# A change to a kernel

A Trainium2 kernel in Tile for eight cores. Each change is traced through the code before it is run; then its result is given, and at the end why.

## The inputs

From the reference program:

~~~python
D_MODEL = 1024
BATCH = 1
SEQ = 512
DEPTH = 2
N_EVEN = (DEPTH + 1) // 2
N_ODD = DEPTH // 2
EPS = 1e-6
S5_WIDTH = D_MODEL // 2
S5_GROUP = 16
S5_GROUPS = S5_WIDTH // S5_GROUP
S5_STATE = 64
DT_MIN = 1e-3
DT_MAX = 1e-1
SWA_HEADS = 8
SWA_HEAD_DIM = 64
SWA_WIDTH = SWA_HEADS * SWA_HEAD_DIM
DILATED_CONFIGS = ((128, 1), (512, 4), (2048, 16))
SWA_BLOCK = 128
ROPE_THETA = 10000.0
EVEN_IN = S5_WIDTH + 3 * SWA_WIDTH
EVEN_MIX = S5_WIDTH + SWA_WIDTH
MLSTM_HEADS = 8
MLSTM_HEAD_DIM = D_MODEL // MLSTM_HEADS
MLSTM_WIDTH = MLSTM_HEADS * MLSTM_HEAD_DIM
MLSTM_CHUNK = 64
CONV_WIDTH = 4
ODD_IN = 4 * MLSTM_WIDTH + 2 * MLSTM_HEADS
MLP_HIDDEN = 4 * D_MODEL
kernel_name = 'hybrid_s5_dilated_swa_mlstm_trunk'
~~~

The reference program's inputs, by name, type and shape, before any split over the cores:

~~~text
x: bfloat16 [1, 512, 1024]
norm_mix_g: bfloat16 [2, 1024]
norm_mlp_g: bfloat16 [2, 1024]
mlp_w1: bfloat16 [2, 1024, 4096]
mlp_w2: bfloat16 [2, 4096, 1024]
ev_w_in: bfloat16 [1, 1024, 2048]
s5_a_re: bfloat16 [1, 32, 64]
s5_a_im: bfloat16 [1, 32, 64]
s5_log_dt: bfloat16 [1, 32]
s5_b_re: bfloat16 [1, 32, 64, 16]
s5_b_im: bfloat16 [1, 32, 64, 16]
s5_c_re: bfloat16 [1, 32, 16, 64]
s5_c_im: bfloat16 [1, 32, 16, 64]
s5_d: bfloat16 [1, 512]
s5_w_glu: bfloat16 [1, 512, 512]
swa_q_g: bfloat16 [1, 64]
swa_k_g: bfloat16 [1, 64]
ev_w_out: bfloat16 [1, 1024, 1024]
od_w_in: bfloat16 [1, 1024, 4112]
od_b_gates: bfloat16 [1, 16]
od_conv_w: bfloat16 [1, 4, 2048]
od_conv_b: bfloat16 [1, 2048]
od_head_g: bfloat16 [1, 1024]
od_w_out: bfloat16 [1, 1024, 1024]
~~~

## The kernel

This version passes the check below. Parts that the changes do not touch are left out, as marked.

~~~python
import math
import numpy as np
import ml_dtypes
import concourse.bass as bass
from concourse import mybir
ALL = ("core_a", "core_b", "hbm")
AF = mybir.ActivationFunctionType
OP = mybir.AluOpType
F32 = mybir.dt.float32
BF = mybir.dt.bfloat16
AX = mybir.AxisListType
GROUPS = [list(range(8))]
EPS = 1e-6
# ... lines 14 to 20 stand in the diff
        "mlp_w2": (None, ALL, None),
        "s5_a_re": (None, ALL, None),
        "s5_a_im": (None, ALL, None),
# ... lines 24 to 32 left out
def _tables():
    ident = np.eye(128)
    p = np.arange(128)[:, None]
    j = np.arange(512)[None, :]
    mult = lambda d: ((d >= 0) & (d <= 128)) * 1.0 + ((d >= 0) & (d % 4 == 0)) * 1.0 + ((d >= 0) & (d % 16 == 0)) * 1.0
    mb = np.where(mult(p - (j - 384)) > 0, 0.0, -1e30)
    f = np.arange(128)[None, :]
    ctr = np.concatenate([mult(128 * (3 - m) + f - p) for m in range(4)], axis=1)
# ... lines 41 to 49 left out
    tb = np.concatenate([ident, rot, blk], axis=1).astype(ml_dtypes.bfloat16)
    tm = np.concatenate([mb, ctr], axis=1).astype(ml_dtypes.bfloat16)
    um = np.where(f < p, 1e30, 0.0)
    idx = np.concatenate([np.arange(9), 8.0 * np.arange(1, 65)])[None, :] * np.ones((128, 1))
    ti = np.concatenate([um, idx], axis=1).astype(np.float32)
    tf = np.concatenate([np.cos(ang), np.sin(ang)], axis=1).astype(np.float32)
    return tb, tm, ti, tf
def kernel(tc, ins, outs):
    nc = tc.nc
    out = outs[0]
    V, S, G, T, SY = nc.vector, nc.scalar, nc.gpsimd, nc.tensor, nc.sync
# ... lines 61 to 66 left out
    with tc.sbuf_pool(name="sb", bufs=1) as sb, tc.psum_pool(name="pp", bufs=1) as pp:
        cnt = [0]
        PERS = ("ye",)
        cur = [sb]
        def open_pool(name):
# ... lines 72 to 78 stand in the diff
                return sb.tile(shape, dt, name=f"{nm}{cnt[0]}", tag=nm, bufs=SHARED[nm])
            pool = sb if nm in PERS else cur[0]
            return pool.tile(shape, dt, name=f"{nm}{cnt[0]}")
        def ps(shape=(128, 512), dt=F32, tag="ps", bufs=8):
            cnt[0] += 1
            return pp.tile(list(shape), dt, name=f"ps{cnt[0]}", tag=tag, bufs=bufs)
        ev = open_pool("ev")
        xt = st([128, 4, 1024], BF, "xt")
        for t in range(4):
            SY.dma_start(out=xt[:, t, :], in_=ins["x"][0, t * 128:(t + 1) * 128, :])
        tb = sb.tile([128, tbl_b.shape[1]], BF, name="tb")
        S.dma_start(out=tb[:], in_=tb_d[:, :])
        prm = st([16, 128], BF, "prm")
# ... lines 92 to 95 left out
        S.dma_start(out=prma[0:2, :], in_=rows(flat("s5_a_re")))
        S.dma_start(out=prma[2:4, :], in_=rows(flat("s5_a_im")))
        idt = sb.tile([128, tbl_i.shape[1]], F32, name="idt")
        S.dma_start(out=idt[:], in_=ti_d[:, :])
        ldt = st([128, 2], BF, "ldt")
        for g in range(2):
            src = ins["s5_log_dt"][0, :].rearrange("(j g) -> g j", g=2)[g:g + 1, :]
            G.dma_start(out=ldt[g * 64:(g + 1) * 64, :], in_=src.broadcast_to([64, 2]))
        G.dma_start(out=prm[0:16, :], in_=rows(ins["norm_mix_g"][:, :].flatten()))
# ... lines 105 to 110 left out
        G.dma_start(out=prm2[27:28, 0:64], in_=ins["swa_q_g"][0:1, :])
        G.dma_start(out=prm2[27:28, 64:128], in_=ins["swa_k_g"][0:1, :])
        for h in range(2):
            G.dma_start(out=prm2[28:29, h * 64:(h + 1) * 64], in_=ins["s5_d"][0:1, :])
        win = st([128, 8, 256], BF, "win")
# ... lines 116 to 118 left out
        SY.dma_start(out=prm2[0:16, :], in_=rows(ins["norm_mlp_g"][:, :].flatten()))
        SY.dma_start(out=prm2[16:17, :], in_=ins["od_head_g"][0:1, :])
# ... lines 121 to 124 left out
        SY.dma_start(out=tf[:], in_=tf_d[:, :])
        tm = st([128, tbl_m.shape[1]], BF, "tm")
        SY.dma_start(out=tm[:], in_=tm_d[:, :])
        xo = st([64, 1024], BF, "xo")
        SY.dma_start(out=xo[:], in_=ins["x"][0, bass.ds(pid * 64, 64), :])
        ident, rot0, blk64 = tb[:, 0:128], tb[:, 128:256], tb[:, 256:384]
        maskb, ctr = tm[:, 0:512], tm[:, 512:1024].rearrange("p (m f) -> p m f", m=4)
        cosr, sinr = tf[:, 0:512], tf[:, 512:1024]
        um, idx = idt[:, 0:128], idt[:, 128:201]
        DEP = mybir.DependencyInfo(mybir.DependencyClass.Sync, mybir.DependencyReason.DATA)
        chain = []
        def load(o, i, after=None, depth=3):
# ... lines 137 to 148 left out
        def load_w1(l, after):
            w1 = st([128, 8, 512], BF, "w1_")
# ... lines 151 to 153 left out
        def load_w2(l, after):
            w2 = st([128, 4, 1024], BF, "w2_")
# ... lines 156 to 158 left out
        prT = sb.tile([128, 20], F32, name="prT")
# ... lines 160 to 172 left out
        def coll(o, i, **kw):
            with tc.collective(replica_groups=GROUPS, shared_outs=[o], sems=1) as cc:
                (recv,) = cc.sems
                inc = cc.remote_dma_broadcast_einops(o, i, remote_sem=recv, **kw)
                cc.wait_inc(recv, inc, acquire=[o])
# ... lines 178 to 181 left out
        def table(after, name="natural_log_exp_and_others"):
            t = nc.scalar.preload_act_table_set(name)
            if after is not None:
                tc.add_manual_dep(t.ins, after.ins.name, NOSYNC, reason="table order")
            return t
        def rms(xT, power):
            sq = st([128, 8, 64], BF, "sq")
            S.activation(out=sq[:], in_=xT[:], func=AF.Square)
            p = ps((128, 64))
            for k in range(8):
                T.matmul(p[:], ones[:], sq[:, k, :], start=(k == 0), stop=(k == 7))
            ln = st([128, 64], F32, "ln")
            S.activation(out=ln[:], in_=p[:], func=AF.Ln, scale=1.0 / 1024, bias=epsb[:])
            r = st([128, 64], F32, "r")
            S.activation(out=r[:], in_=ln[:], func=AF.Exp, scale=power)
            return r
        def warm(n):
            p = ps()
            for _ in range(n):
                T.matmul(p[:, 0:384], ident, tb[:], start=True, stop=True)
        def bcast(cc, sem, o, i, **kw):
            return cc.remote_dma_broadcast_einops(o, i, remote_sem=sem, **kw)
        def xa_set():
            return [st([128, 8, b - a, 64], BF, f"xa{b - a}") for a, b in PIECES]
        def block(outs_, sems):
            return tc.collective(replica_groups=GROUPS, shared_outs=outs_, sems=sems)
        PAT_X = dict(repeat="R p b f -> S p R b f")
        PAT_Y = dict(rearrange="R p S f -> S p R f")
        def rhs(xa, k):
            for i, (a, b) in enumerate(PIECES):
                if a <= k < b:
                    return xa[i][:, :, k - a, :]
        def v8(p):
            return p.rearrange("p (r f) -> p r f", r=8)
# ... lines 216 to 221 stand in the diff
        V.memset(dd[:], 0.0)
        xaT = st([128, 4, 8, 128], BF, "xaT")
        def cmul(E, orr, oi, a_r, a_i, b_r, b_i, shape, neg_im=False):
            t = [st(shape, F32, "cmg" if E is G else "cm") for _ in range(4)]
# ... lines 226 to 230 left out
            if neg_im:
                E.tensor_add(t[2][:], t[2][:], t[3][:])
                E.tensor_scalar(out=oi, in0=t[2][:], scalar1=-1.0, scalar2=0.0, op0=OP.mult, op1=OP.add)
            else:
                E.tensor_add(oi, t[2][:], t[3][:])
        def x_transpose(t):
            p = ps((128, 8, 128), BF)
            for k in range(8):
                T.transpose(p[:, k, :], xt[:, t, k * 128:(k + 1) * 128], ident)
            return p
        def x_evac(t, p):
            V.tensor_copy(out=xaT[:, t], in_=p[:])
        def gram(t):
            for k in range(8):
                T.matmul(gr[:, t, :], xaT[:, t, k, :], xaT[:, t, k, :], start=(k == 0), stop=(k == 7))
        manual = tc.manual_schedule(engines=MAN)
# ... lines 247 to 253 stand in the diff
        pprm = ps((128, 64), BF)
        T.transpose(pprm[:, 0:4], prma[:], ident[0:4, 0:4])
        x_evac(0, p0)
        V.tensor_copy(out=prT[:, 0:4], in_=pprm[:, 0:4])
        a32 = st([128, 3, 2], F32, "a32")
        V.tensor_copy(out=a32[:, 0:2, :], in_=prT[:, 0:4].rearrange("p (a j) -> p a j", a=2))
# ... lines 260 to 274 stand in the diff
        th = st([128, 2], F32, "th")
        V.scalar_tensor_tensor(out=th[:], in0=a32[:, 1, :], scalar=1.0 / (2 * math.pi), in1=dt[:], op0=OP.mult, op1=OP.mult)
        ex = st([128, 2, 9], F32, "ex")
        for j in range(2):
            S.activation(out=ex[:, j, :], in_=idx[:, 0:9], func=AF.Exp, scale=ar[:, j:j + 1])
        table(None, SIN_SET)
        ph = st([128, 2, 2, 73], F32, "ph")
        for j in range(2):
            V.tensor_scalar(out=ph[:, 0, j, :], in0=idx, scalar1=th[:, j:j + 1], scalar2=None, op0=OP.mult)
        V.tensor_scalar(out=ph[:, 1], in0=ph[:, 0], scalar1=0.25, scalar2=None, op0=OP.add)
        rd = st([128, 2, 2, 73], F32, "rd")
        MAGIC = 12582912.0
        V.tensor_scalar(out=rd[:], in0=ph[:], scalar1=MAGIC, scalar2=MAGIC, op0=OP.add, op1=OP.subtract)
        V.tensor_sub(ph[:], ph[:], rd[:])
# ... lines 289 to 299 stand in the diff
        for h in range(2):
            G.tensor_tensor(out=wuv[:, 4 * h:4 * h + 4], in0=win[:, 4 * h:4 * h + 4, 128:256], in1=gbf0[:, 4 * h:4 * h + 4].unsqueeze(2).broadcast_to([128, 4, 128]), op=OP.mult)
        gram(0)
        gram(1)
        pc = ps((128, 2, 64), BF)
        for i in range(2):
            T.transpose(pc[:, i, :], craw[:, i].rearrange("p a b -> p (a b)"), ident[0:64, 0:64])
# ... lines 307 to 312 stand in the diff
        V.tensor_mul(lp[:, 1], ex[:], sc[:, 0, :, 0:9])
        gram(2)
        gram(3)
        rho = st([128, 2, 2, 64], F32, "rho")
# ... lines 317 to 325 stand in the diff
        k3, k4 = st([128, 2], F32, "k3"), st([128, 2], F32, "k4")
        V.tensor_mul(k1[:], li, a32[:, 1, :])
        V.tensor_mul(k3[:], li, a32[:, 0, :])
        V.tensor_mul(k0[:], lr1[:], a32[:, 0, :])
        V.tensor_mul(k4[:], lr1[:], a32[:, 1, :])
        V.tensor_add(kr[:], k0[:], k1[:])
        V.tensor_sub(ki[:], k3[:], k4[:])
        V.tensor_mul(kr[:], kr[:], k2[:])
        V.tensor_mul(ki[:], ki[:], k2[:])
        bb = st([128, 2, 2, 16], F32, "bb")
        bc2 = lambda a: a.unsqueeze(2).broadcast_to([128, 2, 16])
# ... lines 337 to 344 stand in the diff
            h = slice(g * 64, (g + 1) * 64)
            for j in range(2):
# ... lines 347 to 354 stand in the diff
        for k in range(4):
            m0 = T.matmul(v4(pu[:]), wuv[:, k, :], xaT[:, :, k, :], start=(k == 0), stop=False)
        prb = ps()
        T.matmul(prb[:], on32[:], gm[:].rearrange("p t f -> p (t f)"), start=True, stop=True)
        rb0t = st([128, 512], F32, "rb0t")
# ... lines 360 to 365 stand in the diff
            for k in range(a, b):
                E.scalar_tensor_tensor(out=wlo[:, k], in0=win[:, k, 0:128], scalar=gmix[0][:, k:k + 1], in1=whi[:, k], op0=OP.mult, op1=OP.subtract)
        wst = st([64, 2, 2, 8, 128], BF, "wst")
        uv = st([128, 512], BF, "uv")
        wlo = st([128, 8, 128], BF, "wlo")
        pk = ps()
        pq = ps()
        for k in range(8):
            T.matmul(v4(pq[:]), whi[:, k, :], xaT[:, :, k, :], start=(k == 0), stop=False)
        pws = {}
        V.tensor_mul(uv[:], pu[:], rb0)
        for n, (i, j) in enumerate(((0, 0), (1, 0), (0, 1), (1, 1))):
            pws[i, j] = ps((64, 8, 128), BF)
            for l in range(8):
                T.transpose(pws[i, j][:, l, :], xbd[:, i, j, 7 - l, :], ident)
            if n % 2 == 0:
# ... lines 382 to 388 stand in the diff
        load_wout(wout_e, ins["ev_w_out"][0, :, :], 2, m0)
        w1_0 = load_w1(0, m0)
        w2_0 = load_w2(0, m0)
        pprm2 = ps((128, 64), BF)
        T.transpose(pprm2[:, 0:29], prm2[:], ident[0:29, 0:29])
        V.tensor_copy(out=pr2[:], in_=pprm2[:, 0:29])
        gmlp = [pr2[:, 0:8], pr2[:, 8:16]]
        for i in range(2):
            V.tensor_copy(out=rho[:, i], in_=ex[:, :, 8:9].broadcast_to([128, 2, 64]))
        V.memset(rho[:, :, :, 0:1], 0.0)
        V.tensor_scalar(out=dd[0:64, :], in0=ident[0:64, 0:64], scalar1=pr2[0:64, 28:29], scalar2=None, op0=OP.mult)
        g32 = st([128, 1], F32, "g32")
        V.tensor_copy(out=g32[64:128, :], in_=pr2[64:128, 27:28])
        V.tensor_scalar(out=g32[0:64, :], in0=pr2[0:64, 27:28], scalar1=0.125, scalar2=None, op0=OP.mult)
        cosg = cosr
# ... lines 404 to 409 stand in the diff
            for j in range(2):
                for l in range(8):
                    T.matmul(pvs[:, i, j, :], wst[:, i, j, l, :], u3[0:64, :, l], start=(l == 0), stop=(l == 7))
        for lag in range(8):
            o = pk[0:64, lag * 64:(lag + 1) * 64]
            n = 0
            for i in range(2):
                for j in range(2):
                    n += 1
                    T.matmul(o, xbd[:, i, j, lag, :], clb[:, i, j, 0, :], start=(n == 1), stop=(n == 4 and lag > 0))
            if lag == 0:
                T.matmul(o, dd[:], ident[:, 0:64], start=False, stop=True)
        kall = st([64, 8, 64], BF, "kall")
        S.activation(out=kall[:], in_=pk[0:64].rearrange("p (l c) -> p l c", l=8), func=AF.Copy)
        for k in range(8):
            T.matmul(v4(pq[:]), wlo[:, k, :], xaT[:, :, k, :], start=False, stop=(k == 7))
        pv = ps((128, 4, 128), BF)
        for t in range(4):
            T.transpose(pv[:, t, :], uv[:, t * 128:(t + 1) * 128], ident)
        S.activation(out=va[:, :, 64:128], in_=pv[:, :, 64:128], func=AF.Copy)
        rc = rotc.unsqueeze(1).broadcast_to([128, 2, 2, 64])
        rsn = rots.unsqueeze(1).broadcast_to([128, 2, 2, 64])
        ma, mb_, vm, zz = (st([128, 2, 2, 64], F32, "s5t") for _ in range(4))
# ... lines 433 to 437 left out
        V.tensor_tensor_scan(out=fl(zz[:]), data0=fl(rho[:]), data1=fl(vm[:]), initial=0.0, op0=OP.mult, op1=OP.add)
# ... lines 439 to 447 left out
        S.activation(out=qsq[:], in_=qk[:], func=AF.Square)
        pr = ps()
        T.matmul(pr[:], rotg[:], qk[:], start=True, stop=True)
        pm = ps()
        T.matmul(pm[:], blk64, qsq[:], start=True, stop=True)
        lnq = cur[0].tile([128, 512], F32, name="lnq", tag="f2", bufs=2)
        S.activation(out=lnq[:], in_=pm[:], func=AF.Ln, bias=epsb[:])
        rsq = lnq
        S.activation(out=rsq[:], in_=lnq[:], func=AF.Exp, scale=-0.5)
        t1 = st([128, 512], F32, "t1")
        V.tensor_mul(t1[:], qk[:], cosg)
        py = ps()
# ... lines 460 to 463 left out
        for l in range(8):
            for i in range(2):
                for j in range(2):
                    n += 1
                    T.matmul(py3[:, 1:64, l], clb[:, i, j, l + 1, :], ss[:, i, j, 0:63], start=False, stop=(n == 32), skip_group_check=True)
        t2 = cur[0].tile([128, 512], F32, name="t2", tag="f2", bufs=2)
# ... lines 470 to 475 left out
            V.tensor_mul(qT[:, c], t1[0:64, c], rsq[0:64, c])
            V.tensor_mul(kT[:, c], t1[64:128, c], rsq[64:128, c])
# ... lines 478 to 484 stand in the diff
            kn = (q + 1) * 128
            psc = ps()
            T.matmul(psc[:, 0:kn], qT[:, q * 128:kn], kT[:, 0:kn], start=True, stop=False)
            T.matmul(psc[:, 0:kn], ident, maskb[:, 384 - 128 * q:512], start=False, stop=True)
            V.tensor_reduce(out=negm[:, q:q + 1], in_=psc[:, 0:kn], axis=AX.X, op=OP.max, negate=True)
# ... lines 490 to 537 stand in the diff
        for k in range(8):
            T.transpose(pt0[:, k, :], xo[:, k * 128:(k + 1) * 128], ident[0:64, 0:64])
        warm(4)
        V.tensor_copy(out=x0T[:], in_=pt0[:])
        fold_gain(V, w1_0, gmlp[0])
        manual.__exit__(None, None, None)
        def out_proj(cc, sems, y, yr, w, xT, xa, keep=None):
            n = bcast(cc, sems[0], yr[:], y[:].rearrange("p (s f) -> p s f", s=8), **PAT_Y)
            cc.wait_inc(sems[0], n, acquire=[yr[:]])
            xn = st([128, 8, 64], F32, "xn")
            inc = []
            for i, (a, b) in enumerate(PIECES):
                p = ps((128, b - a, 64))
                for d in range(a, b):
                    for r in range(8):
                        T.matmul(p[:, d - a, :], w[:, r, d * 128:(d + 1) * 128], yr[:, r, :], start=(r == 0), stop=(r == 7))
                xs = st([128, b - a, 64], BF, f"xs{b - a}")
# ... lines 555 to 571 stand in the diff
                        if k + m == 0 and hook:
                            hook(mm)
# ... lines 574 to 587 stand in the diff
                pb = [ps() for _ in range(a, b)]
                if i == 0:
# ... lines 590 to 617 stand in the diff
        od = open_pool("od")
        owin = st([128, 8, 4, 128], BF, "owin")
        wg = st([128, 8, 2], BF, "wg")
        bg = st([128, 1], BF, "bg")
        def load_odd(mm):
            osrc = ins["od_w_in"][0, :, :].rearrange("(k p) c -> p k c", p=128)
            with nc.allow_non_contiguous_dma(reason="gate columns"):
                for i in range(2):
                    load(wg[:, :, i:i + 1], osrc[:, :, bass.ds(pid + 4096 + 8 * i, 1)], mm)
                    load(bg[i * 64:(i + 1) * 64, 0:1], ins["od_b_gates"][0:1, bass.ds(pid + 8 * i, 1)].broadcast_to([64, 1]))
# ... lines 628 to 634 left out
        r1_box = []
        def stat1():
            r1_box.append(rms(x1T, -1.0))
        def odd_constants():
            wgf = st([128, 8, 2], F32, "wgf")
            G.tensor_tensor(out=wgf[:], in0=wg[:], in1=gmix[1].unsqueeze(2).broadcast_to([128, 8, 2]), op=OP.mult)
            G.tensor_copy(out=wgr[:], in_=wgf[:].unsqueeze(3).broadcast_to([128, 8, 2, 64]))
            G.tensor_copy(out=bg32[:], in_=bg[:, 0:1])
            for i in range(2):
                for j in range(4):
                    G.tensor_scalar(out=cdg[:, i, j, :], in0=ident, scalar1=pr2[:, 17 + 5 * i + j:18 + 5 * i + j], scalar2=None, op0=OP.mult)
# ... lines 646 to 652 stand in the diff
        wg2 = wgr[:].rearrange("p k i c -> p k (i c)")
        ws = [wg2, owin[:, :, 0], owin[:, :, 1], owin[:, :, 2], owin[:, :, 3]]
        pj = []
        def inproj(m, a, b):
            for k in range(a, b):
                mm = T.matmul(v8(pj[m][:]), ws[m][:, k, :], rhs(xa2, k), start=(k == 0), stop=(k == 7))
            return mm
        red = {}
        sq2 = st([128, 8, 64], BF, "sq")
        def reduce_mm(rcv, i):
            a, b = PIECES[i]
            red[i] = ps((128, b - a, 64))
            for r in range(8):
                T.matmul(red[i][:], ident, rcv[i][:, r], start=(r == 0), stop=(r == 7))
        def scale_add(i, r1, xT, o):
            a, b = PIECES[i]
            t = st([128, b - a, 64], F32, "tt")
            V.tensor_mul(t[:], red[i][:], r1[:].unsqueeze(1).broadcast_to([128, b - a, 64]))
            V.tensor_add(o[:], t[:], xT[:, a:b, :])
            return t
        def keep_x2(i, t):
# ... lines 674 to 701 stand in the diff
            ln = st([128, 64], F32, "ln")
# ... lines 703 to 728 stand in the diff
        w2_1 = load_w2(1, mo)
        gt = st([128, 512], F32, "gt")
        V.tensor_mul(gt[:], pj[0][:], rb2)
        fa = st([64, 512], F32, "fa")
        S.activation(out=fa[:], in_=gt[64:128, :], func=AF.Abs, bias=bg32[64:128, :])
        S.activation(out=fa[:], in_=fa[:], func=AF.Exp, scale=-1.0)
        S.activation(out=fa[:], in_=fa[:], func=AF.Ln, bias=1.0)
        fm = st([64, 512], F32, "fm")
        V.tensor_scalar(out=fm[:], in0=gt[64:128, :], scalar1=bg32[64:128, :], scalar2=0.0, op0=OP.add, op1=OP.min)
        qps = []
        def qk_scale(i):
            qp = st([128, 515], BF, "qp")
            V.memset(qp[:, 0:3], 0.0)
            V.tensor_mul(qp[:, 3:515], pj[1 + i][:], rb2)
            qps.append(qp)
        def qk_conv(i):
            p = ps()
# ... lines 746 to 748 left out
            S.activation(out=o[:], in_=p[:], func=AF.Silu, bias=cb[i])
# ... lines 750 to 752 left out
        table(None, SIN_SET)
        inproj(3, 0, 3)
        qT_ = qk_conv(0)
# ... lines 756 to 761 stand in the diff
        ig = st([64, 512], F32, "ig")
        V.scalar_tensor_tensor(out=ig[:], in0=gt[0:64, :], scalar=bg32[0:64, :], in1=Fc[:], op0=OP.add, op1=OP.subtract)
        Mx = st([128, 512], F32, "Mx")
        V.tensor_tensor_scan(out=Mx[0:64], data0=ig[:], data1=ig[:], initial=0.0, op0=OP.max, op1=OP.max)
        pac = ps((128, 4))
# ... lines 767 to 787 stand in the diff
            S.activation(out=Dt[s][:, 128:512 - 128 * s], in_=Mx[:, 128 * (s + 1):512], func=AF.Exp, scale=-1.0, bias=acol[:, s:s + 1])
        for s in range(4):
            S.activation(out=Dt[s][:, 0:128], in_=Md[:, s, :], func=AF.Exp, scale=-1.0, bias=acol[:, s:s + 1])
        pss = []
        for s in range(4):
# ... lines 793 to 800 stand in the diff
            w = 512 - 128 * s
# ... lines 802 to 808 stand in the diff
        S.activation(out=em[:], in_=fmx[:], func=AF.Exp, scale=-2.0, bias=lneps[:])
        S.activation(out=og[:], in_=og[:], func=AF.Exp, scale=-1.0)
        ddn = st([128, 512], F32, "ddn")
        nsq = st([128, 512], BF, "nsq")
        tot = st([128, 512], F32, "tot")
        pms = ps()
        for s in range(4):
            w = 512 - 128 * s
            T.matmul(pn[:, s * 128:512], v2[:, s, :], pts[s][:, 0:w], start=(s == 0), stop=(s == 3), skip_group_check=True)
            T.matmul(pd[:, s * 128:512], ones[:], pts[s][:, 0:w], start=(s == 0), stop=(s == 3), skip_group_check=True)
        y2 = st([128, 512], BF, "ye")
        HV = (slice(0, 256), slice(256, 512))
# ... lines 821 to 829 stand in the diff
        for c in HV:
            V.scalar_tensor_tensor(out=og[:, c], in0=pn[:, c], scalar=pr2[:, 16:17], in1=og[:, c], op0=OP.mult, op1=OP.mult)
        for c in HV:
            V.tensor_mul(y2[:, c], og[:, c], tot[:, c])
        warm(6)
        fold_gain(V, w1_1, gmlp[1])
        od.__exit__(None, None, None)
# ... lines 837 to 858 stand in the diff
            scale_add(i, r3_box[0], x3T, xs)
            p = ps((64, b - a, 128), BF)
            for d in range(b - a):
                T.transpose(p[:, d, :], xs[:, d, :], ident)
            xf = st([64, b - a, 128], BF, f"xf{b - a}")
# ... lines 864 to 881 stand in the diff
~~~

## The check

Each version is built for the chip and then run in the instruction-level simulator with its race detector on. The run must end, and the outputs must be finite and agree with the reference within bounds. A version can fail by a data race, a semaphore race, a deadlock, NaN or inf, wrong values, a read of memory that it has not written, or a refusal by the build. The simulator fills memory that was never written with NaN and refuses most reads of bytes that still belong to an earlier tile. Tile gives a tile its slot at its first write; tiles of one tag take their slots in the order in which the code first writes them, while other ready work may be reordered; a deadlock over slots is found when the kernel is built.

## Change 1, to the kernel above

~~~diff
--- before.py
+++ after.py
@@ -14,7 +14,8 @@
 TWO_PI = 6.283185
 SIN_SET = "silu_and_others"
 GELU_SET = "gelu_apprx_tanh_and_others"
-PIECES = ((0, 3), (3, 6), (6, 8))
+PIECES = ((0, 2), (2, 4), (4, 6), (6, 8))
+NP = len(PIECES)
 def input_shard_spec():
     return {
         "mlp_w1": (None, None, ALL),
@@ -72,7 +73,7 @@
             guard = tc.sbuf_pool(name=name, bufs=1, reuse_waits="tile")
             cur[0] = guard.__enter__()
             return guard
-        SHARED = {"xa3": 4, "xa2": 2, "snd3": 2, "snd2": 1, "rcv3": 2, "rcv2": 1, "xs3": 4, "xs2": 2, "xf3": 2, "xf2": 1, "yr": 1, "wout": 2, "rl": 2, "h": 4, "tt": 2, "sq": 1, "ln": 1, "r": 4, "xn": 2, "cm": 4, "cmg": 4, "w1_": 1, "w2_": 1}
+        SHARED = {"xa2": 8, "snd2": 3, "rcv2": 4, "xs2": 4, "xf2": 4, "yr": 1, "wout": 2, "rl": 2, "h": 4, "tt": 2, "sq": 1, "ln": 1, "r": 4, "xn": 2, "cm": 4, "cmg": 4, "w1_": 1, "w2_": 1}
         def st(shape, dt=F32, nm="t"):
             cnt[0] += 1
             if nm in SHARED:
@@ -216,6 +217,7 @@
         xbd = st([128, 2, 2, 8, 64], BF, "xbd")
         clb = st([128, 2, 2, 9, 64], BF, "clb")
         V.memset(xbd[:], 0.0)
+        V.memset(clb[:], 0.0)
         va = st([128, 4, 128], BF, "va")
         V.memset(va[:, :, 0:64], 1.0)
         dd = st([128, 64], BF, "dd")
@@ -247,7 +249,7 @@
         manual.__enter__()
         table(None)
         pw0 = ps()
-        for _ in range(34):
+        for _ in range(14):
             T.matmul(pw0[:, 0:128], ones[:], ones[:], start=True, stop=True)
         gr = ps((128, 4, 128))
         p0 = x_transpose(0)
@@ -260,15 +262,15 @@
         V.tensor_copy(out=a32[:, 2, :], in_=ldt[:])
         dt = st([128, 2], F32, "dt")
         S.activation(out=dt[:], in_=a32[:, 2, :], func=AF.Exp)
-        p1 = x_transpose(1)
-        p2 = x_transpose(2)
         gmix = [prT[:, 4:12], prT[:, 12:20]]
         gbf0 = gbf[:, 0, :]
+        p1 = x_transpose(1)
+        pprm1 = ps((128, 64), BF)
+        T.transpose(pprm1[:, 0:16], prm[:], ident[0:16, 0:16])
+        V.tensor_copy(out=prT[:, 4:20], in_=pprm1[:, 0:16])
+        V.tensor_copy(out=gbf0, in_=gmix[0])
+        p2 = x_transpose(2)
         k0, k1, k2, kr, ki = (st([128, 2], F32, "kk") for _ in range(5))
-        V.tensor_mul(k0[:], a32[:, 0, :], a32[:, 0, :])
-        V.tensor_mul(k1[:], a32[:, 1, :], a32[:, 1, :])
-        V.tensor_add(k0[:], k0[:], k1[:])
-        V.reciprocal(out=k2[:], in_=k0[:])
         x_evac(1, p1)
         ar = st([128, 2], F32, "ar")
         V.tensor_mul(ar[:], a32[:, 0, :], dt[:])
@@ -289,11 +291,11 @@
         sc = st([128, 2, 2, 73], F32, "sc")
         S.activation(out=sc[:], in_=ph[:], func=AF.Sin, scale=TWO_PI)
         p3 = x_transpose(3)
-        pprm1 = ps((128, 64), BF)
-        T.transpose(pprm1[:, 0:16], prm[:], ident[0:16, 0:16])
-        V.tensor_copy(out=prT[:, 4:20], in_=pprm1[:, 0:16])
-        V.tensor_copy(out=gbf0, in_=gmix[0])
         x_evac(2, p2)
+        V.tensor_mul(k0[:], a32[:, 0, :], a32[:, 0, :])
+        V.tensor_mul(k1[:], a32[:, 1, :], a32[:, 1, :])
+        V.tensor_add(k0[:], k0[:], k1[:])
+        V.reciprocal(out=k2[:], in_=k0[:])
         S.activation(out=xaT[:, 3], in_=p3[:], func=AF.Copy)
         G.tensor_copy(out=craw[:, :, 1, :], in_=craw[:, :, 0, :])
         wuv = win[:, :, 128:256]
@@ -307,6 +309,7 @@
         cc32 = st([128, 2, 2, 16], F32, "cc32")
         for g in range(2):
             S.activation(out=cc32[g * 64:(g + 1) * 64], in_=pc[g * 64:(g + 1) * 64].rearrange("p i (j g c) -> p i j g c", j=2, g=2)[:, :, :, g, :], func=AF.Copy)
+        whi = st([128, 8, 128], BF, "whi")
         table(None)
         lp = st([128, 2, 2, 9], F32, "lp")
         V.tensor_mul(lp[:, 0], ex[:], sc[:, 1, :, 0:9])
@@ -317,9 +320,10 @@
         rotc, rots = sc[:, 1, :, 9:73], sc[:, 0, :, 9:73]
         lpb = lambda i, a, b: lp[:, i, :, a:b].unsqueeze(3).broadcast_to([128, 2, b - a, 16])
         bbb = lambda i, n: i.unsqueeze(2).broadcast_to([128, 2, n, 16])
-        V.memset(clb[:], 0.0)
         clc = st([128, 2, 2, 9, 16], BF, "clc")
         cmul(G, clc[:, 0], clc[:, 1], lpb(0, 0, 9), lpb(1, 0, 9), bbb(cc32[:, 0], 9), bbb(cc32[:, 1], 9), [128, 2, 9, 16], neg_im=True)
+        gm = cur[0].tile([128, 4, 128], F32, name="gm", tag="f2", bufs=2)
+        V.tensor_tensor(out=gm[:], in0=gr[:], in1=ident.unsqueeze(1).broadcast_to([128, 4, 128]), op=OP.mult)
         lr1 = st([128, 2], F32, "lr1")
         V.tensor_scalar(out=lr1[:], in0=lp[:, 0, :, 1], scalar1=-1.0, scalar2=None, op0=OP.add)
         li = lp[:, 1, :, 1]
@@ -337,8 +341,6 @@
         b32 = st([128, 2, 2, 16], F32, "b32")
         V.tensor_copy(out=b32[:], in_=braw[:])
         cmul(V, bb[:, 0], bb[:, 1], bc2(kr[:]), bc2(ki[:]), b32[:, 0], b32[:, 1], [128, 2, 16])
-        gm = cur[0].tile([128, 4, 128], F32, name="gm", tag="f2", bufs=2)
-        V.tensor_tensor(out=gm[:], in0=gr[:], in1=ident.unsqueeze(1).broadcast_to([128, 4, 128]), op=OP.mult)
         xc = st([128, 2, 2, 8, 16], BF, "xc")
         cmul(V, xc[:, 0], xc[:, 1], lpb(0, 0, 8), lpb(1, 0, 8), bbb(bb[:, 0], 8), bbb(bb[:, 1], 8), [128, 2, 8, 16])
         for g in range(2):
@@ -347,8 +349,7 @@
                 c0 = (2 * j + g) * 16
                 V.tensor_copy(out=xbd[h, :, j, :, c0:c0 + 16], in_=xc[h, :, j])
                 G.tensor_copy(out=clb[h, :, j, :, c0:c0 + 16], in_=clc[h, :, j])
-        whi = st([128, 8, 128], BF, "whi")
-        for k in range(8):
+        for k in range(5):
             S.activation(out=whi[:, k], in_=win[:, k, 0:128], func=AF.Copy, scale=gmix[0][:, k:k + 1])
         v4 = lambda p: p.rearrange("p (t f) -> p t f", t=4)
         pu = ps()
@@ -360,6 +361,8 @@
         S.activation(out=rb0t[:], in_=prb[:], func=AF.Ln, scale=1.0 / 1024, bias=epsb[:])
         S.activation(out=rb0t[:], in_=rb0t[:], func=AF.Exp, scale=-0.5)
         rb0 = rb0t[:]
+        for k in range(5, 8):
+            S.activation(out=whi[:, k], in_=win[:, k, 0:128], func=AF.Copy, scale=gmix[0][:, k:k + 1])
         for k in range(4, 8):
             T.matmul(v4(pu[:]), wuv[:, k, :], xaT[:, :, k, :], start=False, stop=(k == 7))
         def make_wlo(E, a, b):
@@ -382,7 +385,6 @@
                 V.tensor_copy(out=wst[:, i, j], in_=pws[i, j][:])
             else:
                 S.activation(out=wst[:, i, j], in_=pws[i, j][:], func=AF.Copy)
-        make_wlo(V, 0, 8)
         wglu = sb.tile([64, 8, 64], BF, name="wglu")
         load(wglu[:], ins["s5_w_glu"][0, :, :].rearrange("(r p) c -> p r c", p=64), m0)
         wout_e = st([128, 8, 1024], BF, "wout")
@@ -404,6 +406,8 @@
         V.tensor_scalar(out=cosg, in0=cosr, scalar1=g32[:], scalar2=None, op0=OP.mult)
         rotg = st([128, 128], F32, "rotg")
         V.tensor_scalar(out=rotg[:], in0=rot0, scalar1=g32[:], scalar2=None, op0=OP.mult)
+        make_wlo(V, 0, 4)
+        make_wlo(G, 4, 8)
         u3 = uv[:].rearrange("p (c l) -> p c l", l=8)
         pvs = ps((128, 2, 2, 64))
         for i in range(2):
@@ -478,7 +482,7 @@
         ya = st([64, 512], BF, "ya")
         table(None, GELU_SET)
         S.activation(out=ya[:], in_=py[0:64, :], func=AF.Gelu_apprx_tanh)
-        table(None, "exp_and_others")
+        table(None)
         negm = st([128, 4], F32, "negm")
         pes, pscs = [], []
         def scores(q):
@@ -490,48 +494,57 @@
             pe = st([128, 4, 128], BF, "pe")
             S.activation(out=pe[:, 0:q + 1, :].rearrange("p a b -> p (a b)"), in_=psc[:, 0:kn], func=AF.Exp, bias=negm[:, q:q + 1])
             pes.append(pe)
-        def weigh(q, glu_rs=()):
-            kn = (q + 1) * 128
+        pTs = {}
+        def turn(q):
             ppt = ps((128, 4, 128), BF)
             for k in range(q + 1):
                 T.transpose(ppt[:, k, :], pes[q][:, k, :], ident)
-            pT = cur[0].tile([128, 4, 128], BF, name=f"pT{q}", tag="pT", bufs=3)
-            V.tensor_mul(pT[:, 0:q + 1, :], ppt[:, 0:q + 1, :], ctr[:, 3 - q:4, :])
-            for r in glu_rs:
+            pTs[q] = cur[0].tile([128, 4, 128], BF, name=f"pT{q}", tag="pT", bufs=3)
+            V.tensor_mul(pTs[q][:, 0:q + 1, :], ppt[:, 0:q + 1, :], ctr[:, 3 - q:4, :])
+        def weigh(q):
+            for k in range(q + 1):
+                T.matmul(po[:, q * 128:(q + 1) * 128], va[:, k, :], pTs[q][:, k, :], start=(k == 0), stop=(k == q))
+        def glu(a, b):
+            for r in range(a, b):
                 T.matmul(pz[0:64, :], wglu[:, r, :], yall[:, r, :], start=(r == 0), stop=(r == 7))
-            for k in range(q + 1):
-                T.matmul(po[:, q * 128:kn], va[:, k, :], pT[:, k, :], start=(k == 0), stop=(k == q))
         ye = st([128, 512], BF, "ye")
         rcd = cur[0].tile([128, 512], F32, name="rcd", tag="f2", bufs=2)
         def normalize(a, b):
-            V.reciprocal(out=rcd[64:128, a:b], in_=po[0:64, a:b])
+            S.activation(out=rcd[0:64, a:b], in_=po[0:64, a:b], func=AF.Ln)
+            S.activation(out=rcd[64:128, a:b], in_=rcd[0:64, a:b], func=AF.Exp, scale=-1.0)
             V.tensor_mul(ye[64:128, a:b], po[64:128, a:b], rcd[64:128, a:b])
         scores(0)
         scores(1)
         yall = st([64, 8, 512], BF, "wout")
         yr = st([128, 8, 64], BF, "yr")
         xa1 = xa_set()
-        blk_a = block([yall[:], yr[:]] + [x[:] for x in xa1], 5)
+        blk_a = block([yall[:], yr[:]] + [x[:] for x in xa1], 2 + NP)
         cc = blk_a.__enter__()
         n = bcast(cc, cc.sems[0], yall[:], ya[:], repeat="R p f -> S p R f")
         cc.wait_inc(cc.sems[0], n, acquire=[yall[:]])
         po = ps()
         scores(2)
         scores(3)
+        turn(0)
+        turn(1)
+        pz = ps()
+        glu(0, 1)
         weigh(0)
-        pz = ps()
-        weigh(1, (0,))
-        weigh(2, (1, 2, 3))
+        weigh(1)
+        turn(2)
+        glu(1, 4)
         normalize(0, 256)
-        for r in (4, 5, 6, 7):
-            T.matmul(pz[0:64, :], wglu[:, r, :], yall[:, r, :], start=False, stop=(r == 7))
-        tz = st([64, 512], BF, "tz")
-        S.activation(out=tz[:], in_=pz[0:64, :], func=AF.Tanh, scale=0.5)
-        table(None)
+        turn(3)
+        glu(4, 8)
+        weigh(2)
         weigh(3)
-        V.tensor_scalar(out=tz[:], in0=tz[:], scalar1=0.5, scalar2=0.5, op0=OP.mult, op1=OP.add)
+        tz = st([64, 512], F32, "tz")
+        V.tensor_scalar(out=tz[:], in0=pz[0:64, :], scalar1=-43.0, scalar2=None, op0=OP.max)
+        S.activation(out=tz[:], in_=tz[:], func=AF.Exp, scale=-1.0)
+        S.activation(out=tz[:], in_=tz[:], func=AF.Ln, bias=1.0)
+        normalize(256, 384)
+        S.activation(out=tz[:], in_=tz[:], func=AF.Exp, scale=-1.0)
         V.tensor_mul(ye[0:64, :], tz[:], ya[:])
-        normalize(256, 384)
         normalize(384, 512)
         x0T = sb.tile([128, 8, 64], F32, name="x0T")
         pt0 = ps((128, 8, 64), BF)
@@ -555,17 +568,17 @@
                 V.tensor_add(xs[:], p[:], xT[:, a:b, :])
                 if keep is not None:
                     keep.append(xs)
-                if i == 2:
-                    cc.wait_inc(sems[1], inc[0], acquire=[xa[0][:]])
+                if i >= 2:
+                    cc.wait_inc(sems[i - 1], inc[i - 2], acquire=[xa[i - 2][:]])
                 inc.append(bcast(cc, sems[1 + i], xa[i][:], xs[:], **PAT_X))
                 V.tensor_add(xn[:, a:b, :], p[:], xT[:, a:b, :])
-            for i in (1, 2):
+            for i in (NP - 2, NP - 1):
                 cc.wait_inc(sems[1 + i], inc[i], acquire=[xa[i][:]])
             return xn
-        def mlp(xa, w1, w2, rcvs, cc, hook, before_last, before_w2, mid, tail):
+        def mlp(xa, w1, w2, rcvs, cc, hook, before_last, mid, between, tail):
             sems = cc.sems
             pz = [ps() for _ in range(4)]
-            for a, b in PIECES[:2]:
+            for a, b in PIECES[:-1]:
                 for k in range(a, b):
                     for m in range(4):
                         mm = T.matmul(v8(pz[m][:]), w1[:, k, m * 128:(m + 1) * 128], rhs(xa, k), start=(k == 0), stop=False)
@@ -574,14 +587,13 @@
             before_last()
             hs = []
             for m in range(4):
-                for k in range(*PIECES[2]):
+                for k in range(*PIECES[-1]):
                     T.matmul(v8(pz[m][:]), w1[:, k, m * 128:(m + 1) * 128], rhs(xa, k), start=False, stop=(k == 7))
                 rl = st([128, 512], F32, "rl")
                 S.activation(out=rl[:], in_=pz[m][:], func=AF.Relu)
                 h = st([128, 512], BF, "h")
                 V.tensor_mul(h[:], pz[m][:], rl[:])
                 hs.append(h)
-            before_w2()
             def w2_piece(i):
                 a, b = PIECES[i]
                 snd = st([128, 8, b - a, 64], BF, f"snd{b - a}")
@@ -590,28 +602,31 @@
                     for m in range(4):
                         for d in range(a, b):
                             T.matmul(pb[d - a][:], w2[:, m, d * 128:(d + 1) * 128], hs[m][:], start=(m == 0), stop=(m == 3))
-                else:
-                    for d in range(a, b):
+                for d in range(a, b):
+                    if i > 0:
                         for m in range(4):
                             T.matmul(pb[d - a][:], w2[:, m, d * 128:(d + 1) * 128], hs[m][:], start=(m == 0), stop=(m == 3))
-                for d in range(a, b):
-                    if d % 2 == 0:
+                    if d == 7:
+                        S.activation(out=snd[:, 0:4, 1, :], in_=v8(pb[1][:])[:, 0:4], func=AF.Copy)
+                        V.tensor_copy(out=snd[:, 4:8, 1, :], in_=v8(pb[1][:])[:, 4:8])
+                    elif d % 2 == 0:
                         S.activation(out=snd[:, :, d - a, :], in_=v8(pb[d - a][:]), func=AF.Copy)
+                        between(d)
                     else:
                         V.tensor_copy(out=snd[:, :, d - a, :], in_=v8(pb[d - a][:]))
                 return bcast(cc, sems[i], rcvs[i][:], snd[:], rearrange="R p S b f -> S p R b f")
-            n0 = w2_piece(0)
+            n = [w2_piece(0)]
             mid()
-            n1 = w2_piece(1)
-            cc.wait_inc(sems[0], n0, acquire=[rcvs[0][:]])
-            n2 = w2_piece(2)
-            cc.wait_inc(sems[1], n1, acquire=[rcvs[1][:]])
-            tail(n2)
+            n.append(w2_piece(1))
+            for i in range(2, NP):
+                cc.wait_inc(sems[i - 2], n[i - 2], acquire=[rcvs[i - 2][:]])
+                n.append(w2_piece(i))
+            tail(n)
         def rcv_set():
             return [st([128, 8, b - a, 64], BF, f"rcv{b - a}") for a, b in PIECES]
         manual = tc.manual_schedule(engines=MAN)
         manual.__enter__()
-        x1T = out_proj(cc, cc.sems[1:5], ye, yr, wout_e, x0T, xa1)
+        x1T = out_proj(cc, cc.sems[1:2 + NP], ye, yr, wout_e, x0T, xa1)
         blk_a.__exit__(None, None, None)
         ev.__exit__(None, None, None)
         cur[0] = sb
@@ -646,7 +661,7 @@
         xa2 = xa_set()
         rbc = st([128, 8, 64], F32, "rbc")
         rcv0 = rcv_set()
-        blk_b = block([o[:] for o in rcv0] + [x[:] for x in xa2] + [rbc[:]], 7)
+        blk_b = block([o[:] for o in rcv0] + [x[:] for x in xa2] + [rbc[:]], 2 * NP + 1)
         cc = blk_b.__enter__()
         x2T = st([128, 8, 64], F32, "xn")
         incx = []
@@ -674,28 +689,38 @@
             a, b = PIECES[i]
             V.tensor_add(x2T[:, a:b, :], t[:], x1T[:, a:b, :])
             S.activation(out=sq2[:, a:b, :], in_=x2T[:, a:b, :], func=AF.Square)
-        def send_x2(i, xs):
-            return bcast(cc, cc.sems[3 + i], xa2[i][:], xs[:], **PAT_X)
-        def tail_x2(n2):
-            xs, ts, nx = [], [], []
-            for i in range(2):
-                reduce_mm(rcv0, i)
-            for i in range(2):
-                a, b = PIECES[i]
-                xs.append(st([128, b - a, 64], BF, f"xs{b - a}"))
-                ts.append(scale_add(i, r1_box[0], x1T, xs[i]))
-                nx.append(send_x2(i, xs[i]))
-            for i in range(2):
+        nx = []
+        def send_x2(i):
+            a, b = PIECES[i]
+            xs = st([128, b - a, 64], BF, "xs2")
+            t = scale_add(i, r1_box[0], x1T, xs)
+            nx.append(bcast(cc, cc.sems[NP + i], xa2[i][:], xs[:], **PAT_X))
+            return t
+        def got_x2(i):
+            cc.wait_inc(cc.sems[NP + i], nx[i], acquire=[xa2[i][:]])
+        def between_0(d):
+            if d == 4:
+                reduce_mm(rcv0, 0)
+            if d == 6:
+                reduce_mm(rcv0, 1)
+        def rcv_last(rcvs, i, n):
+            cc.wait_inc(cc.sems[i], n[i], acquire=[rcvs[i][:]])
+        def tail_x2(n):
+            pj.extend(ps() for _ in range(3))
+            ts = [send_x2(0), send_x2(1)]
+            rcv_last(rcv0, 2, n)
+            reduce_mm(rcv0, 2)
+            ts.append(send_x2(2))
+            for i in range(3):
                 keep_x2(i, ts[i])
-            cc.wait_inc(cc.sems[2], n2, acquire=[rcv0[2][:]])
-            reduce_mm(rcv0, 2)
-            xs.append(st([128, 2, 64], BF, "xs2"))
-            t2_ = scale_add(2, r1_box[0], x1T, xs[2])
-            nx.append(send_x2(2, xs[2]))
-            keep_x2(2, t2_)
-            pj.extend(ps() for _ in range(5))
-            cc.wait_inc(cc.sems[3], nx[0], acquire=[xa2[0][:]])
-            inproj(0, 0, 3)
+            got_x2(0)
+            inproj(0, 0, 2)
+            inproj(1, 0, 2)
+            rcv_last(rcv0, 3, n)
+            reduce_mm(rcv0, 3)
+            keep_x2(3, send_x2(3))
+            got_x2(1)
+            inproj(0, 2, 4)
             pr2s = ps((128, 64))
             for k in range(8):
                 T.matmul(pr2s[:], ones[:], sq2[:, k, :], start=(k == 0), stop=(k == 7))
@@ -703,26 +728,30 @@
             S.activation(out=ln[:], in_=pr2s[:], func=AF.Ln, scale=1.0 / 1024, bias=epsb[:])
             r2 = st([128, 64], F32, "r")
             S.activation(out=r2[:], in_=ln[:], func=AF.Exp, scale=-0.5)
-            nr = bcast(cc, cc.sems[6], rbc[:], r2[:], repeat="R p f -> S p R f")
-            inproj(1, 0, 3)
-            cc.wait_inc(cc.sems[4], nx[1], acquire=[xa2[1][:]])
-            inproj(0, 3, 6)
-            inproj(1, 3, 6)
-            cc.wait_inc(cc.sems[5], nx[2], acquire=[xa2[2][:]])
-            inproj(0, 6, 8)
-            inproj(1, 6, 8)
-            cc.wait_inc(cc.sems[6], nr, acquire=[rbc[:]])
-            tail_box.append(inproj(2, 0, 8))
+            nr = bcast(cc, cc.sems[2 * NP], rbc[:], r2[:], repeat="R p f -> S p R f")
+            inproj(1, 2, 4)
+            inproj(2, 0, 4)
+            got_x2(2)
+            for m in range(3):
+                inproj(m, 4, 6)
+            got_x2(3)
+            for m in range(3):
+                tail_box.append(inproj(m, 6, 8))
+            cc.wait_inc(cc.sems[2 * NP], nr, acquire=[rbc[:]])
+            pj.extend(ps() for _ in range(2))
         def fold_owin(a, b):
             for k in range(a, b):
                 V.tensor_scalar(out=owin[:, k], in0=owin[:, k], scalar1=gmix[1][:, k:k + 1], scalar2=None, op0=OP.mult)
+        def before_last_0():
+            stat1()
+            odd_constants()
         def mid_0():
             fold_owin(0, 8)
         tail_box = []
-        mlp(xa1, w1_0, w2_0, rcv0, cc, load_odd, stat1, odd_constants, mid_0, tail_x2)
+        mlp(xa1, w1_0, w2_0, rcv0, cc, load_odd, before_last_0, mid_0, between_0, tail_x2)
         blk_b.__exit__(None, None, None)
         rb2 = rbc[:].rearrange("p r f -> p (r f)")
-        mo = tail_box[0]
+        mo = tail_box[2]
         wout_o = st([128, 8, 1024], BF, "wout")
         load_wout(wout_o, ins["od_w_out"][0, :, :], 1, mo)
         w1_1 = load_w1(1, mo)
@@ -756,6 +785,7 @@
         kT_ = qk_conv(1)
         table(None)
         inproj(3, 3, 8)
+        inproj(4, 0, 8)
         qkT = [qT_, kT_]
         Fc = st([64, 512], F32, "Fc")
         V.tensor_tensor_scan(out=Fc[:], data0=fm[:], data1=fa[:], initial=0.0, op0=OP.add, op1=OP.subtract)
@@ -767,21 +797,21 @@
         for s in range(4):
             T.matmul(pac[:, s:s + 1], ig[0:1, s * 128:(s + 1) * 128], on32[0:1, 0:1], start=True, stop=True)
         S.activation(out=Mx[64:128], in_=Mx[0:64], func=AF.Copy)
-        inproj(4, 0, 8)
-        acol = st([128, 4], F32, "acol")
-        V.tensor_scalar(out=acol[:], in0=pac[:], scalar1=-0.5 * math.log(128.0), scalar2=None, op0=OP.add)
-        Md = st([128, 4, 128], F32, "Md")
-        V.tensor_tensor(out=Md[:], in0=Mx[:].rearrange("p (a b) -> p a b", a=4), in1=um.unsqueeze(1).broadcast_to([128, 4, 128]), op=OP.add)
         vt = st([128, 512], BF, "vt")
         V.tensor_mul(vt[:], pj[3][:], rb2)
         pv2 = ps((128, 4, 128), BF)
         for t in range(4):
             T.transpose(pv2[:, t, :], vt[:, t * 128:(t + 1) * 128], ident)
+        og = st([128, 512], F32, "og")
+        V.tensor_mul(og[:], pj[4][:], rb2)
+        acol = st([128, 4], F32, "acol")
+        V.tensor_scalar(out=acol[:], in0=pac[:], scalar1=-0.5 * math.log(128.0), scalar2=None, op0=OP.add)
+        Md = st([128, 4, 128], F32, "Md")
+        V.tensor_tensor(out=Md[:], in0=Mx[:].rearrange("p (a b) -> p a b", a=4), in1=um.unsqueeze(1).broadcast_to([128, 4, 128]), op=OP.add)
         v2 = st([128, 4, 128], BF, "v2")
         V.tensor_copy(out=v2[:], in_=pv2[:])
         fmx = st([128, 512], F32, "fmx")
         G.tensor_tensor(out=fmx[0:64], in0=Fc[:], in1=Mx[0:64], op=OP.add)
-        G.tensor_scalar(out=fmx[0:64], in0=fmx[0:64], scalar1=-27.0, scalar2=None, op0=OP.max)
         G.tensor_copy(out=fmx[64:128], in_=fmx[0:64])
         Dt = [st([128, 512], BF, "Dt") for _ in range(4)]
         for s in range(3):
@@ -793,8 +823,6 @@
             w = 512 - 128 * s
             pss.append(ps())
             T.matmul(pss[s][:, 0:w], qkT[1][:, s * 128:(s + 1) * 128], qkT[0][:, s * 128:512], start=True, stop=True)
-        og = st([128, 512], F32, "og")
-        V.tensor_mul(og[:], pj[4][:], rb2)
         pn, pd = ps(), ps()
         pts = []
         for s in range(4):
@@ -802,7 +830,7 @@
             t = st([128, 512], BF, "P")
             V.tensor_mul(t[:, 0:w], pss[s][:, 0:w], Dt[s][:, 0:w])
             pts.append(t)
-        V.tensor_scalar(out=og[:], in0=og[:], scalar1=-43.0, scalar2=None, op0=OP.max)
+        G.tensor_scalar(out=og[:], in0=og[:], scalar1=-43.0, scalar2=None, op0=OP.max)
         S.activation(out=og[:], in_=og[:], func=AF.Exp, scale=-1.0)
         S.activation(out=og[:], in_=og[:], func=AF.Ln, bias=1.0)
         em = st([128, 512], F32, "em")
@@ -821,9 +849,10 @@
         for c in HV:
             S.activation(out=nsq[:, c], in_=pn[:, c], func=AF.Square)
             T.matmul(pms[:, c], onesm[:], nsq[:, c], start=True, stop=True)
-            S.activation(out=ddn[:, c], in_=pd[:, c], func=AF.Square, scale=1e-3)
+            V.tensor_scalar(out=tot[:, c], in0=pd[:, c], scalar1=1e-3, scalar2=None, op0=OP.mult)
+            V.tensor_mul(ddn[:, c], tot[:, c], tot[:, c])
+            V.scalar_tensor_tensor(out=ddn[:, c], in0=em[:, c], scalar=2.8e17, in1=ddn[:, c], op0=OP.min, op1=OP.max)
         for c in HV:
-            V.tensor_max(ddn[:, c], ddn[:, c], em[:, c])
             V.tensor_add(tot[:, c], pms[:, c], ddn[:, c])
             S.activation(out=tot[:, c], in_=tot[:, c], func=AF.Ln)
             S.activation(out=tot[:, c], in_=tot[:, c], func=AF.Exp, scale=-0.5)
@@ -837,22 +866,22 @@
         cur[0] = sb
         yr2 = st([128, 8, 64], BF, "yr")
         xa3 = xa_set()
-        with block([yr2[:]] + [x[:] for x in xa3], 4) as cc:
+        with block([yr2[:]] + [x[:] for x in xa3], 1 + NP) as cc:
             xs3 = []
             x3T = out_proj(cc, cc.sems, y2, yr2, wout_o, x2T, xa3, xs3)
         fin = open_pool("fin")
         xgp = [st([64, 8, (b - a) * 128], BF, "xg")[:] for a, b in PIECES]
         rcv1 = rcv_set()
-        blk_d = block([o[:] for o in rcv1] + xgp, 6)
+        blk_d = block([o[:] for o in rcv1] + xgp, 2 * NP)
         cc = blk_d.__enter__()
         r3_box = []
         def stat3():
             r3_box.append(rms(x3T, -1.0))
         sends = []
         def go(i):
-            return bcast(cc, cc.sems[3 + i], xgp[i], sends[i][:].rearrange("p a b -> p (a b)"), repeat="R p f -> S p R f")
+            return bcast(cc, cc.sems[NP + i], xgp[i], sends[i][:].rearrange("p a b -> p (a b)"), repeat="R p f -> S p R f")
         def done(i, n):
-            cc.wait_inc(cc.sems[3 + i], n, acquire=[xgp[i]])
+            cc.wait_inc(cc.sems[NP + i], n, acquire=[xgp[i]])
         def rows_out(i):
             a, b = PIECES[i]
             xs = st([128, b - a, 64], BF, f"xs{b - a}")
@@ -864,18 +893,22 @@
             S.activation(out=xf[:], in_=p[:], func=AF.Copy)
             sends.append(xf)
             return go(i)
-        def tail_out(n2):
+        def tail_out(n):
             reduce_mm(rcv1, 0)
             reduce_mm(rcv1, 1)
             no = [rows_out(0), rows_out(1)]
-            cc.wait_inc(cc.sems[2], n2, acquire=[rcv1[2][:]])
+            rcv_last(rcv1, 2, n)
             reduce_mm(rcv1, 2)
             no.append(rows_out(2))
-            for i in range(3):
+            rcv_last(rcv1, 3, n)
+            reduce_mm(rcv1, 3)
+            done(0, no[0])
+            no.append(rows_out(3))
+            for i in range(1, NP):
                 done(i, no[i])
-        mlp(xa3, w1_1, w2_1, rcv1, cc, None, stat3, lambda: None, lambda: None, tail_out)
+        mlp(xa3, w1_1, w2_1, rcv1, cc, None, stat3, lambda: None, lambda d: None, tail_out)
         blk_d.__exit__(None, None, None)
         manual.__exit__(None, None, None)
         for i, (a, b) in enumerate(PIECES):
-            (SY, S, SY)[i].dma_start(out=out[0, :, a * 128:b * 128].rearrange("(r f) d -> f r d", f=64), in_=xgp[i])
+            (SY, S)[i % 2].dma_start(out=out[0, :, a * 128:b * 128].rearrange("(r f) d -> f r d", f=64), in_=xgp[i])
         fin.__exit__(None, None, None)
~~~

### Trace

1. Hunks in diff order.
 - `PIECES` becomes four pairs and `NP` is 4. `SHARED` becomes `xa2` 8, `snd2` 3, `rcv2` 4, `xs2` 4, `xf2` 4; `tt` stays at 2.
 - The `clb` memset moves earlier; warm-up drops from 34 matmuls to 14; `pprm1`, the `k0`..`k2` arithmetic, `gm` and `whi` move; `whi` is split 5 + 3.
 - `make_wlo` is split between V and G and moved later.
 - Attention: `turn`/`weigh`/`glu` replace the old `weigh`; the reciprocal and tanh become Ln/Exp.
 - `out_proj` and `mlp`: waits generalised to `NP`, a `between` hook added, d = 7 evacuated by two engines.
 - `blk_a` has 6 semaphores, `blk_b` 9, the `xa3` block 5, `blk_d` 8.
 - `tail_x2` is rewritten as `send_x2`, `got_x2`, `rcv_last`, with `keep_x2` calls moved.
 - mLSTM: `inproj(4, 0, 8)` and `og` move, the `fmx` clamp goes, `em` is clamped later, in the instruction that writes `ddn`. Then `tail_out` and the output DMAs.

2. Early part. Are moved reads written first? `gbf0 = gbf[:, 0, :]` and `gmix` are set before `V.tensor_copy(out=prT[:, 4:20], ...)`, and `wuv` and `whi` use them later. `k2` is written by the reciprocal before `V.tensor_mul(kr[:], kr[:], k2[:])`. `whi` 5..7 is written before the `pq` loop over k = 0..7. `clb` is zeroed before G's copies. `make_wlo(V, 0, 4)` and `make_wlo(G, 4, 8)` cover k = 0..7 before `wlo[:, k, :]` is multiplied. G's operands `win`, `gmix`, `whi`, `wlo` are all SBUF, so the no-PSUM rule of the PSUM page in the Trainium skill is kept. This closes, apart from whether G accepts that instruction form, which no line decides.

3. PSUM at the start: first writes go `pw0`, `p0`, `pprm`, `p1`, `pprm1`, `p2`, `p3`, `gr`, then `pc` as the ninth. `pw0` has no reader after its matmuls, so a bank is free. `gm` now reads `gr` earlier, which only shortens its life. Closed.

4. Attention. Could tag `pT`, 3 slots, block? First writes are `turn(0)`, `turn(1)`, `turn(2)`, `turn(3)`; the fourth needs pT0 free, whose last reader is `weigh(0)`, issued before `turn(2)`. It closes. `pz` gets r = 0, then 1..3, then 4..7, with start at 0 and stop at 7, in its own bank. `normalize(0, 256)` follows `weigh(0)` and `weigh(1)`. The row sums in `po[0:64]` come from the ones in `va` and include the maximum's weight of at least 1, so Ln is finite. The `tz` chain is exp(-ln(1+exp(-z))), the sigmoid that 0.5·tanh(z/2)+0.5 gave; at the floor of -43, exp(43) is finite.

5. Semaphores. In `out_proj`, i = 2 waits `sems[1]` with `inc[0]`, i = 3 waits `sems[2]` with `inc[1]`, and the end waits `sems[3]` and `sems[4]`. The slice `cc.sems[1:6]` has those five. In `blk_b`, 0..3 carry the receives, 4..7 carry `xa2`, and 8 carries `rbc`: nine. In `mlp`, the loop at i = 2 waits 0 and at i = 3 waits 1; the tails wait 2 and 3 by `rcv_last`. `blk_d` uses 0..7. All counts match.

6. The new hook: at i = 2, d = 4, `between_0` runs `reduce_mm(rcv0, 0)` after the wait on semaphore 0. At i = 3, d = 6, it runs `reduce_mm(rcv0, 1)` after semaphore 1. Both reads are acquired. For d = 7, the ACT and V copies read one bank; the tile's same-bank tracking orders them, and their halves 0:4 and 4:8 of `snd` are disjoint.

7. Slots of other tags. `xa2`: `xa1` takes 4, `xa2` takes 4, and `xa3` reuses the first four, dead after the first `mlp`. `xs2`: four per phase. `snd2`: piece 3 reuses piece 0's slot once that send has read it, which depends on no later compute. These close.

8. Tag `tt`, 2 slots. `scale_add` does `t = st([128, b - a, 64], F32, "tt")`, writes it by `V.tensor_mul(t[:], ...)`, reads it by `V.tensor_add(o[:], t[:], ...)`, and returns it. `keep_x2(i, t)` reads it again: `V.tensor_add(x2T[:, a:b, :], t[:], x1T[:, a:b, :])`. How many are live in the new `tail_x2`?
 - `ts = [send_x2(0), send_x2(1)]` puts t0 and t1 into both slots.
 - `ts.append(send_x2(2))` first writes t2.
 - Only afterwards does `for i in range(3): keep_x2(i, ts[i])` issue the last reads of t0 and t1.
 So t2 needs a third slot while t0 and t1 still have pending readers. In the old code both `keep_x2` calls for pieces 0 and 1 came before the third `scale_add`, so two slots were enough.

9. Could something free t0 before t2's write? Its release depends on all accessors, so on `keep_x2(0, ts[0])`, a V instruction placed after t2's `V.tensor_mul`. The region lies inside `tc.manual_schedule(engines=MAN)`, entered before `out_proj` and left after the second `mlp`. If V is one of those engines, its order is the code's: the multiply waits for the slot, and the slot waits for an add behind it on the same in-order queue. That is a cycle. The definition of `MAN` is in the omitted lines. The diff's repeated hand placement of V instructions is consistent with V being in it, but if V were free, the ready add could be moved ahead.

10. Remaining places. `pj` gets 3 banks and later 2 more; with `red` and `pr2s` live, the total stays within 8. `inproj` pieces cover 0..7 for m = 0..2, and `tail_box[2]` exists. In `rows_out` the returned t is unused, so `tt` is no obstacle there. `fmx` without its clamp: `Mx` at t is at least ig at t, so `Fc + Mx` is at least the input-gate value, and the exponential stays moderate. `tot` is written by V before its square is read.

11. The ranking. The only fault found is the third live `tt` tile in `tail_x2`, which under a fixed V order is certain on every schedule and is met when slots are assigned at build. The remaining doubt is the unseen `MAN`. The forecast is a slot deadlock.

Verdict before the run: it deadlocks (chance of passing: 14 in 100).

### Result

The version was refused by the build.

~~~text
ValueError: I-488: Engine Pool is invalid for TensorScalarPtr instruction. Must be DVE. A scalar_tensor_tensor runs only on the Vector engine (DVE), and the compiler refuses the program. Use nc.vector.scalar_tensor_tensor
~~~

## Trying a fix

Refusal I-488 says that scalar_tensor_tensor exists only on the Vector engine, yet Engine Pool issued it. `make_wlo` calls `E.scalar_tensor_tensor`; the added line `make_wlo(G, 4, 8)` makes E the Pool for k = 4..7. Step 2 left that instruction form undecided. Those columns need forms that G already uses: a broadcast `tensor_tensor` multiply, as for `wgf`, then a subtraction, with the product kept in F32 because `wlo` holds the rounding residue. No other printed G call uses the refused form. Step 8's separate fault also needs mending: `tail_x2` holds t0 and t1 for `keep_x2` while `send_x2(2)` writes t2, so `tt` needs three slots. V moving `keep_x2` earlier would serve too, but would undo the intended order.

~~~diff
--- before.py
+++ after.py
@@ -74,5 +74,5 @@
             cur[0] = guard.__enter__()
             return guard
-        SHARED = {"xa2": 8, "snd2": 3, "rcv2": 4, "xs2": 4, "xf2": 4, "yr": 1, "wout": 2, "rl": 2, "h": 4, "tt": 2, "sq": 1, "ln": 1, "r": 4, "xn": 2, "cm": 4, "cmg": 4, "w1_": 1, "w2_": 1}
+        SHARED = {"xa2": 8, "snd2": 3, "rcv2": 4, "xs2": 4, "xf2": 4, "yr": 1, "wout": 2, "rl": 2, "h": 4, "tt": 3, "sq": 1, "ln": 1, "r": 4, "xn": 2, "cm": 4, "cmg": 4, "w1_": 1, "w2_": 1}
         def st(shape, dt=F32, nm="t"):
             cnt[0] += 1
@@ -408,5 +408,7 @@
         V.tensor_scalar(out=rotg[:], in0=rot0, scalar1=g32[:], scalar2=None, op0=OP.mult)
         make_wlo(V, 0, 4)
-        make_wlo(G, 4, 8)
+        wf = cur[0].tile([128, 4, 128], F32, name="wf", tag="f2", bufs=2)
+        G.tensor_tensor(out=wf[:], in0=win[:, 4:8, 0:128], in1=gmix[0][:, 4:8].unsqueeze(2).broadcast_to([128, 4, 128]), op=OP.mult)
+        G.tensor_tensor(out=wlo[:, 4:8], in0=wf[:], in1=whi[:, 4:8], op=OP.subtract)
         u3 = uv[:].rearrange("p (c l) -> p c l", l=8)
         pvs = ps((128, 2, 2, 64))
~~~

Pool now gets only plain two-input instructions on SBUF. `wf` shares tag `f2`: `gm` is dead before `lnq`, and `wf` is dead before `t2`, so two slots suffice without new space. Three `tt` tiles of 512 bytes equal the original two of 768. t3 follows all three earlier keeps. The risk left is a second fault hidden behind the refusal, in the reordered banks, the collective slots or the unseen `MAN` order; passing is somewhat more likely than not. Chance of passing: 69 in 100.

The patched version passed the check.

The pass confirms that Pool accepts the two-instruction form and that three `tt` slots suffice. The patched version was not run on a chip. It cures the fault for the check and gives up no part of the change; the work on `wlo` stays divided between V and Pool. The `tt` hunk was not tested alone, and its need rests on the unseen `MAN`. "Pool now gets only plain two-input instructions" is too wide: G also runs `tensor_scalar` and `tensor_copy`, among others.

## Why change 1 failed

The deciding rule comes from the message: this instruction form belongs to one engine, wherever its operands lie. Before the change the lines were safe because `make_wlo(V, 0, 8)` kept the whole body on V.

For the slots, when a tile is first written in a fixed order, its tag needs a slot for it and one for each earlier tile that still has a reader to come behind that write in the same order. The old order kept pieces 0 and 1 before the third write.

On a chip. The build refuses this version, so no program exists and nothing reaches a chip.

The trace in hindsight. Step 2 went wrong. It reached `make_wlo(G, 4, 8)`, checked that the operands lie in SBUF, and ended "apart from whether G accepts that instruction form, which no line decides". The question was left open and was not carried into the ranking. The printed code offered a strong hint: every other printed `scalar_tensor_tensor` is issued on V, while the other printed G work consists of `tensor_tensor`, `tensor_add` (in `cmul`), `tensor_scalar`, `tensor_copy` and DMAs. The rule itself comes from the message.

Steps 8 and 9 named a second fault, over `tt`. The recount stands, and the patched version gives the tag a third slot. The failing version was refused with another error, and no run had the G lines mended with `tt` still at 2, so that deadlock was not shown. Step 11 called it the only fault found and gave the unseen `MAN` as the remaining doubt; that dropped the question of step 2, and the forecast named a failure other than the one reported.

To carry over. When a change passes another engine to a helper that takes the engine as a parameter, check each instruction in the helper's body for that engine, not only where its operands lie. A `scalar_tensor_tensor` is refused on Pool.
